# A change to a kernel

A Trainium2 kernel in Tile. Each change is traced through the code before it is run; then its result is given, and at the end why.

## The inputs

From the reference program:

~~~python
D_MODEL = 2048
BATCH = 1
SEQ = 256
DEPTH = 2
CHUNK = 64
N_A = DEPTH // 2
N_B = DEPTH - N_A
GDN_HEADS = 16
GDN_DK = 128
GDN_DV = 128
GDN_CONV = 4
GDN_QK_DIM = GDN_HEADS * GDN_DK
GDN_V_DIM = GDN_HEADS * GDN_DV
GDN_IN_DIM = 2 * GDN_QK_DIM + 2 * GDN_V_DIM + 2 * GDN_HEADS
DIFF_HEADS = 8
DIFF_DH = 128
DIFF_QK_DIM = DIFF_HEADS * 2 * DIFF_DH
DIFF_V_DIM = DIFF_HEADS * 2 * DIFF_DH
Q_BLOCK = 128
D_FF = 5632
FFN_CONV = 3
EPS = 1e-6
kernel_name = 'yoco_gdn_diffattn_convffn_trunk'
_drawn_inputs = setup_inputs
def setup_inputs(seed: int = 0) -> dict:
    key = jax.random.key(seed)
    ks = jax.random.split(key, 24)
    f32 = jnp.float32
    def dense(k, shape, fan_in):
        return jax.random.normal(k, shape, f32) * (fan_in ** -0.5)
    def gain(k, shape):
        return 1.0 + 0.02 * jax.random.normal(k, shape, f32)
    dt = jnp.exp(jax.random.uniform(ks[9], (N_A, GDN_HEADS), f32, math.log(1e-3), math.log(1e-1)))
    return {
        'x': jax.random.normal(ks[0], (BATCH, SEQ, D_MODEL), f32),
        'norm_mix_pre': gain(ks[1], (DEPTH, D_MODEL)),
        'norm_mix_post': gain(ks[2], (DEPTH, D_MODEL)),
        'norm_ffn_pre': gain(ks[3], (DEPTH, D_MODEL)),
        'norm_ffn_post': gain(ks[4], (DEPTH, D_MODEL)),
        'gdn_w_in': dense(ks[5], (N_A, D_MODEL, GDN_IN_DIM), D_MODEL),
        'gdn_conv_w': dense(ks[6], (N_A, GDN_CONV, 2 * GDN_QK_DIM + GDN_V_DIM), GDN_CONV),
        'gdn_a_log': jnp.log(jax.random.uniform(ks[7], (N_A, GDN_HEADS), f32, 1.0, 16.0)),
        'gdn_dt_bias': dt + jnp.log(-jnp.expm1(-dt)),
        'gdn_norm_w': gain(ks[8], (N_A, GDN_DV)),
        'gdn_w_out': dense(ks[10], (N_A, GDN_V_DIM, D_MODEL), GDN_V_DIM),
        'kv_norm_w': gain(ks[11], (D_MODEL,)),
        'w_kv': dense(ks[12], (D_MODEL, DIFF_QK_DIM + DIFF_V_DIM), D_MODEL),
        'diff_w_q': dense(ks[13], (N_B, D_MODEL, DIFF_QK_DIM), D_MODEL),
        'diff_lq1': 0.1 * jax.random.normal(ks[14], (N_B, DIFF_DH), f32),
        'diff_lk1': 0.1 * jax.random.normal(ks[15], (N_B, DIFF_DH), f32),
        'diff_lq2': 0.1 * jax.random.normal(ks[16], (N_B, DIFF_DH), f32),
        'diff_lk2': 0.1 * jax.random.normal(ks[17], (N_B, DIFF_DH), f32),
        'diff_subln_w': gain(ks[18], (N_B, 2 * DIFF_DH)),
        'diff_w_o': dense(ks[19], (N_B, DIFF_V_DIM, D_MODEL), DIFF_V_DIM),
        'ffn_w_up': dense(ks[20], (DEPTH, D_MODEL, 2 * D_FF), D_MODEL),
        'ffn_conv_w': dense(ks[21], (DEPTH, FFN_CONV, D_FF), FFN_CONV),
        'ffn_conv_b': 0.01 * jax.random.normal(ks[22], (DEPTH, D_FF), f32),
        'ffn_w_down': dense(ks[23], (DEPTH, D_FF, D_MODEL), D_FF),
    }
def setup_inputs(seed=0):
    import zlib
    import numpy as np
    out = dict(_drawn_inputs(seed))
    spreads = {}
    factors = {'norm_ffn_post': 3.147,
     'kv_norm_w': 13.01,
     'diff_subln_w': 41.512,
     'ffn_conv_b': 6.321,
     'diff_lq1': 2.889,
     'diff_lk1': 2.897}
    for name, (base, spread) in spreads.items():
        noise = np.random.default_rng([zlib.crc32(name.encode()), seed]).standard_normal(out[name].shape)
        drawn = base * np.exp(spread * noise) if base else spread * noise
        out[name] = __import__('jax').numpy.asarray(drawn.astype(out[name].dtype))
    for name, factor in factors.items():
        out[name] = (out[name] * factor).astype(out[name].dtype)
    return out
~~~

## The kernel

This version passes the check below. Parts that the changes do not touch are left out, as marked.

~~~python
import math
import numpy as np
import concourse.bass as bass
import concourse.tile as tile
from concourse import mybir
F32 = mybir.dt.float32
BF16 = mybir.dt.bfloat16
F32R = mybir.dt.float32r
AF = mybir.ActivationFunctionType
ALU = mybir.AluOpType
AX = mybir.AxisListType
P = 128
D = 2048
S = 256
KD = D // P
NH = 16
DFF = 5632
NF = DFF // P
AH = 8
EPS = 1e-6
RAW, HI, LO = 4, 4, 4
LAG = 1
AHEAD = 5
FLIP = 3
WARM = 8
# ... lines 26 to 33 stand in the diff
DRAM = bass.MemoryType.DRAM
def trunk(tc, a, out):
    nc = tc.nc
    with (
        tc.tile_pool(name="const", bufs=1) as cst,
        tc.tile_pool(name="stream", bufs=1) as stp,
        tc.tile_pool(name="big", bufs=15) as bigp,
# ... lines 41 to 43 left out
        tc.tile_pool(name="ax", bufs=4, space=PSUM) as axp,
# ... lines 45 to 47 left out
class Lazy:
    def __init__(self, trunk, name):
        self.trunk, self.name, self.tiles = trunk, name, {}
# ... lines 51 to 54 left out
class Blocks:
    def __init__(self, w, at):
        self.w, self.at = w, at
    def __getitem__(self, i):
        nb, kg = i
        c, k = self.at + 4 * nb, kg * 2 % 8
        return self.w[c:c + 4, kg // 4, :, k * P:(k + 2) * P].rearrange("c p w -> p c w")
class Split:
    def __init__(self, trunk, nk, name):
        self.trunk, self.name, self.nk, self.tiles = trunk, name, nk, {}
    def both(self, k):
        i = k // 4
        if i not in self.tiles:
            self.tiles[i] = self.trunk.q(f"{self.name}_{i}", F32R)
        b = (k % 4) * 512
        return self.tiles[i][:, b:b + 512]
    def hi(self, k):
        return self.both(k)[:, 0:256]
    def lo(self, k):
        return self.both(k)[:, 256:512]
# ... lines 75 to 86 stand in the diff
        return [self.q(f"{name}_{i}", dtype) for i in range(n)]
    def split(self, nk, name):
        return Split(self, nk, name)
    def ax(self, name):
        return self.axp.tile([P, 512], F32, tag="ax", name=name)
    def mm(self, name):
        return self.mmp.tile([P, 512], F32, tag="mm", name=name)
    def t(self, shape, name, tag, bufs=2, dtype=F32):
        return self.tmp.tile(shape, dtype, tag=tag, name=name, bufs=bufs)
    def constants(self):
        nc, cst, a = self.nc, self.cst, self.a
        self.ident = cst.tile([P, P], F32, name="ident")
# ... lines 99 to 139 left out
        self.subw = cst.tile([P, 2], F32, name="subw")
        nc.vector.tensor_scalar(self.subw, self.c["gates"][:, 2:4], 1.0 - LAMBDA_INIT, None, op0=ALU.mult)
    def rsqrt(self, dst, src, scale):
        nc = self.nc
        n = dst.free_size()
        nc.gpsimd.tensor_scalar(dst, src, scale, EPS, op0=ALU.mult, op1=ALU.add)
        nc.gpsimd.tensor_tensor(dst, dst, self.nhalf[:, :n], op=ALU.pow)
    def after_halves(self, n, fn):
        self.due.append([n, fn])
    def raw(self, src, name):
        raw = self.stp.tile([P, 1024], F32, tag="raw", bufs=RAW, name=f"raw_{name}")
# ... lines 151 to 153 left out
    def half(self, src, name, apart=False):
# ... lines 155 to 159 left out
        self.due = [d for d in self.due if d[0] >= 0]
        cut = 2 if self.ahead else 1
        raw = self.ahead.pop(0) if self.ahead else self.raw(src, name)
        if apart:
            x = self.q(f"held_{name}", F32R)
            hi, lo = x[:, 0:1024], x[:, 1024:2048]
        else:
            hi = self.stp.tile([P, 1024], F32R, tag="hi", bufs=HI, name=f"hi_{name}")
            lo = self.stp.tile([P, 1024], F32R, tag="lo", bufs=LO, name=f"lo_{name}")
# ... lines 169 to 173 left out
    def wstat(self, srcs, xT, name, early=0):
        nc = self.nc
        ps = [self.mm(f"ps_{name}_{i}") for i in range(len(srcs))]
        for hf in range(2):
            parts = [self.half(src[hf], f"{name}_{i}_{hf}") for i, src in enumerate(srcs)]
            ks = range(hf * 8, hf * 8 + 8)
            todo = [(k, tt) for tt in range(2) for k in ks if k < early] + [(k, None) for k in ks if k >= early]
            for k, tt in todo:
                w = slice(k % 8 * P, (k % 8 + 1) * P)
                for o, (hi, lo) in zip(ps, parts):
                    x, to = xT.both(k), o
                    if tt is not None:
                        x, to = (y.rearrange("p (a t) -> p a t", a=2)[:, :, tt * P:(tt + 1) * P] for y in (x, to))
                        lx, lt = x[:, 0, :], to[:, 1, :]
                    else:
# ... lines 189 to 201 stand in the diff
    def add_halves(self, dst, ps, name, rows=slice(0, P), scaled=True):
        nc = self.nc
        c = self.t([P, S], f"c_{name}", "c256")
        nc.scalar.copy(c[rows], ps[rows, 256:512])
        nc.vector.tensor_tensor(dst, ps[rows, 0:256], c[rows], op=ALU.add)
        if scaled:
            nc.vector.tensor_tensor(dst, dst, self.rb[rows], op=ALU.mult)
    def xstat(self, src, nk, xT, evac, name, ahead=0):
        for nb in range(4):
            ps = [self.mm(f"ps_{name}_{nb}_{tt}") for tt in range(2)]
            n = nk // 2
            late = ahead if nb == 3 else 0
# ... lines 214 to 233 left out
        for nb in range(4):
# ... lines 235 to 243 left out
    def xstat_piece(self, ps, xT, tt, held, nk, blocks=False):
        nc = self.nc
        for kg, (hi, lo) in held:
            for kk in range(2):
# ... lines 248 to 253 left out
                xh, xl = xT.lhs(k, tt)
# ... lines 255 to 257 left out
    def square(self, tt, q):
        junk = self.t([P, 512], "jk", "junk", dtype=BF16)
# ... lines 260 to 265 stand in the diff
    def pair(self, name):
        return [self.ax(f"{name}_{i}") for i in range(2)]
    def enter_first(self):
        wi, xT, name, keep = self.entry
# ... lines 270 to 285 left out
    def enter(self):
        nc = self.nc
        wi, xT, name, keep = self.entry
# ... lines 289 to 291 left out
            def first(i):
                if i < 4 and i * 4 >= split:
                    quads[i] = self.pair(f"tr_{name}_{i}")
                    for j in range(4):
                        self.flip(quads[i][j % 2], j // 2 * S, i * 4 + j, 0)
# ... lines 297 to 337 left out
        for tt in range(2):
# ... lines 339 to 341 left out
        self.rb = self.t([P, S], f"rb_{name}", "rb", bufs=1)
        nc.vector.tensor_copy(self.rb, pb[:, 0:256])
    def put(self, xT, k, src, wi, tt=None):
        nc = self.nc
        w = self.c["cols"][:, wi, k:k + 1]
        hi, lo = xT.hi(k), xT.lo(k)
        if tt is not None:
            hi, lo = (x[:, tt * P:(tt + 1) * P] for x in (hi, lo))
        nc.scalar.activation(hi, src, AF.Copy, scale=w)
        nc.vector.scalar_tensor_tensor(lo, src, w, hi.bitcast(F32), op0=ALU.mult, op1=ALU.subtract)
# ... lines 352 to 354 left out
        self.after_halves(WP_AFTER, lambda wp=self.wp: self.nc.sync.dma_start(wp, self.a["post"][which:which + 1, :].partition_broadcast(P)))
# ... lines 356 to 358 left out
        junk = self.t([P, 512], f"jp_{nb}_{tt}", "junk", dtype=BF16)
        nc.scalar.activation(junk, ps, AF.Square, accum_out=self.ssp[:, tt, nb:nb + 1])
# ... lines 361 to 378 left out
    def gdn(self):
# ... lines 380 to 383 left out
        xT = self.split(KD, "xT_in")
        first = [a["w_in"][64], a["w_in"][16], a["w_in"][17]]
        def load(q):
            sl = slice(q * 512, (q + 1) * 512)
# ... lines 388 to 390 left out
        for _ in range(WARM):
            nc.tensor.matmul(warm[:, 0:P], self.ones, self.ones, start=True, stop=True)
        self.ahead = [self.raw(None, f"first{i}") for i in range(3)]
# ... lines 394 to 403 left out
        gate, *ks = self.wstat(first, xT, "in")
        ma1 = self.qs(4, "ma1")
        ma2 = self.qs(2, "ma2")
        szt = self.qs(2, "sz")
# ... lines 408 to 450 stand in the diff
        units = self.q("units")
        pt = self.ax("cT_ps")
        nc.tensor.transpose(pt[0:32, 0:P], cc.rearrange("p a h -> p (a h)"), self.ident)
        cT = self.t([32, P], "cT", "jq")
        nc.vector.tensor_copy(cT, pt[0:32, 0:P])
        fl = lambda x: x.rearrange("p a h -> p (a h)")
        for p in range(2):
# ... lines 458 to 501 stand in the diff
    def key_products(self, h, K, MA1, MA2, g):
        nc = self.nc
        k, m1, m2 = K[h], MA1[h], MA2[h]
        pp = self.ax(f"kk_{h}")
        nc.tensor.matmul(pp[:, 0:S], k[:, 0:P], k, start=True, stop=True)
        nc.tensor.matmul(pp[:, S:384], k[:, P:S], k[:, P:S], start=True, stop=True)
        for p, at in ((0, 0), (1, S)):
            junk = self.t([P, P], f"jd{h}", "jd")
# ... lines 510 to 529 stand in the diff
        self.add_halves(s, ps, f"qkv{ct}")
        w = self.c["gconv"]
        y = self.t([P, S], f"y{ct}", "y256")
        nc.scalar.activation(y, s, AF.Copy, scale=w[:, ct, 3:4])
        for j in (1, 2, 3):
            nc.vector.scalar_tensor_tensor(y[:, j:S], s[:, 0:S - j], w[:, ct, 3 - j:4 - j], y[:, j:S], op0=ALU.mult, op1=ALU.add)
        nc.scalar.activation(dst, y, AF.Silu)
    def gates_and_decays(self, ps, ma1, ma2, szt):
# ... lines 538 to 540 left out
        after, upto = szt[0][:, 1024:1152], szt[0][:, 1152:1280]
# ... lines 542 to 549 left out
        w1, w2, ee, z = (szt[0][:, i * S:(i + 1) * S] for i in range(4))
        bg = self.t([P, S], "ba_bg", "y256")
        nc.gpsimd.memset(bg, 0.0)
        B = slice(0, 16)
        nc.scalar.activation(bg[B], s[B], AF.Exp, scale=-1.0)
        nc.vector.tensor_scalar(bg[B], bg[B], 1.0, None, op0=ALU.add)
# ... lines 556 to 562 stand in the diff
        nc.vector.tensor_tensor(w1[A], w1[A], xa[A], op=ALU.min)
        nc.scalar.activation(ee[A], w1[A], AF.Exp)
        nc.scalar.activation(nA[A], g[A, 1:2], AF.Exp)
        nc.vector.tensor_scalar(w1[A], ee[A], 1.0, None, op0=ALU.add)
        nc.scalar.activation(w2[A], w1[A], AF.Ln)
        nc.vector.tensor_scalar(w1[A], w1[A], -1.0, None, op0=ALU.add)
        nc.vector.tensor_scalar(z[A], w1[A], 0.0, None, op0=ALU.is_equal)
        nc.vector.tensor_tensor(w1[A], w1[A], z[A], op=ALU.add)
        nc.vector.tensor_tensor(w2[A], w2[A], z[A], op=ALU.add)
        nc.vector.reciprocal(w1[A], w1[A])
        nc.vector.tensor_tensor(w2[A], w2[A], w1[A], op=ALU.mult)
# ... lines 574 to 586 stand in the diff
                o = (q % 2) * 1024 + p * 512
                m = szt[1][:, o:o + 512].rearrange("p (h i) -> p h i", h=4)
                nc.vector.tensor_tensor(
                    m, upto.unsqueeze(1).to_broadcast([P, 4, P]),
                    bgT[:, p, 32 + q * 4:36 + q * 4].unsqueeze(2).to_broadcast([P, 4, P]), op=ALU.mult)
                gm.append(m)
# ... lines 593 to 600 left out
            m1 = ma1[q].rearrange("p (h a i) -> p h a i", h=4, a=2)[:, :, 1, :]
            m2 = ma2[q // 2].rearrange("p (h a i) -> p h a i", h=8, a=2)[:, (q % 2) * 4:(q % 2) * 4 + 4, 1, :]
            nc.scalar.activation(m1[:, :, 0:P], v(d1), AF.Exp)
            nc.scalar.activation(m2, v(d2), AF.Exp)
            for j in range(4):
                h = q * 4 + j
# ... lines 607 to 613 stand in the diff
            m = ms[grp * 4 // n].rearrange("p (h a i) -> p h a i", h=n, a=2)
            h0 = grp * 4 % n
            for b in range(4):
                bs = slice(b * 32, (b + 1) * 32)
                u = (p * 4 + b) * NH + grp * 4
                self.nc.gpsimd.dma_start(self.um[u:u + 4].rearrange("h j i -> j h i"), m[bs, h0:h0 + 4, 0, bs])
    def eliminate(self, cT, T128, room):
        nc, um, uc, ut, un = self.nc, self.um, self.uc, self.ut, self.un
# ... lines 622 to 630 left out
        nc.gpsimd.tensor_tensor(m, m, cu.unsqueeze(1).to_broadcast([P, 32, 32]), op=ALU.mult)
        for k in range(31):
            n, w = 31 - k, k + 1
            pr = self.t([P, n, w], f"pr{k}", "junk")
            nc.gpsimd.tensor_tensor(
                pr, m[:, k, k + 1:32].unsqueeze(2).to_broadcast([P, n, w]),
                tu[:, k, 0:w].unsqueeze(1).to_broadcast([P, n, w]), op=ALU.mult)
            nc.gpsimd.tensor_tensor(tu[:, k + 1:32, 0:w], tu[:, k + 1:32, 0:w], pr, op=ALU.subtract)
# ... lines 639 to 743 stand in the diff
        self.enter()
        w = self.c["fconv"]
        hT = self.split(NF, f"hT{l}")
        tiles = self.wstats(a[f"w_up{l}"], xT, SIDE, f"up{l}")
        for f in range(NF):
            s = self.t([P, S], f"gs{l}_{f}", "s256")
            self.add_halves(s, next(tiles), f"g{l}_{f}")
            y = self.t([P, S], f"gy{l}_{f}", "y256")
            nc.vector.tensor_scalar(y, s, w[:, l, f, 2:3], w[:, l, f, 3:4], op0=ALU.mult, op1=ALU.add)
# ... lines 753 to 759 stand in the diff
            nc.vector.tensor_tensor(hT.lo(f), u, hT.hi(f).bitcast(F32), op=ALU.subtract)
        self.begin_post(1 + 2 * l, f"f{l}")
        if l == 0:
            self.entry = (2, self.split(KD, "xT_q"), "at", Lazy(self, "hT_kv"))
        self.xstat(a[f"w_dn{l}"], NF, hT, self.evac_post, f"d{l}", ahead=AHEAD)
    def attention(self):
# ... lines 766 to 769 left out
        kq = [kqt[c // 4][:, (c % 4) * 512:(c % 4 + 1) * 512].rearrange("p (a t) -> p a t", a=2) for c in range(2 * AH)]
        for c, ps in enumerate(self.wstats(a["w_q"], xq, SIDE, "aq")):
            self.add_halves(kq[c][:, 1, :], ps, f"aq{c}")
        xkv = self.split(KD, "xT_kv")
        for k in range(KD):
# ... lines 775 to 792 stand in the diff
        self.xstat(a["w_o"], KD, oT, self.evac_post, "ao", ahead=AHEAD)
    def weights_of(self, h, kq, aT):
# ... lines 795 to 805 stand in the diff
            mx = self.t([P, 2], f"mx{c}", "mx2")
            pr = self.t([P, 384], f"pr{c}", "xx", bufs=3)
            for i, sl in enumerate(parts):
                nc.vector.tensor_reduce(mx[:, i:i + 1], s[:, sl], axis=AX.X, op=ALU.max, negate=True)
            for i, sl in enumerate(parts):
                nc.scalar.activation(pr[:, sl], s[:, sl], AF.Exp, bias=mx[:, i:i + 1], accum_out=rs[:, m, i:i + 1])
# ... lines 812 to 853 stand in the diff
        self.h = self.resp.tile([P, 2, D], F32, name="h")
        self.gdn()
        self.ffn(0)
        self.attention()
        self.last = True
        self.ffn(1)
        for tt in range(2):
            for q in range(4):
                if tt == 1:
                    self.update(1, q * 512, 512)
                sl = slice(q * 512, (q + 1) * 512)
# ... lines 865 to 873 left out
def _layout(i):
    f = np.float32
    w_in = np.zeros((D, 65 * P), f)
# ... lines 877 to 879 left out
    cols = np.zeros((P, 6, KD), f)
# ... lines 881 to 930 left out
~~~

## The check

Each version is built for the chip and then run in the instruction-level simulator with its race detector on. The run must end, and the outputs must be finite and agree with the reference within bounds. A version can fail by a data race, a semaphore race, a deadlock, NaN or inf, wrong values, a read of memory that it has not written, or a refusal by the build. The simulator fills memory that was never written with NaN and refuses most reads of bytes that still belong to an earlier tile. Tile gives a tile its slot at its first write; tiles of one tag take their slots in the order in which the code first writes them, while other ready work may be reordered; a deadlock over slots is found when the kernel is built.

## Change 1, to the kernel above

~~~diff
--- before.py
+++ after.py
@@ -26,8 +26,7 @@
 EARLY = 8
 SIDE = 2
 WP_AFTER = 7
-KEY_LAG, MERGE_AT, HOME_AT = 8, 11, 8
-SMALL = 4
+BACK_AT, HOME_AT = 11, 8
 NEG = -1.0e30
 LAMBDA_INIT = 0.8 - 0.6 * math.exp(-0.3)
 PSUM = bass.MemoryType.PSUM
@@ -75,12 +74,67 @@
     def lhs(self, k, tt):
         x = self.both(k)
         return x[:, tt * P:(tt + 1) * P], x[:, 256 + tt * P:256 + (tt + 1) * P]
+class Heads:
+    DEPTH = 6
+    def __init__(self, trunk, MA1, MA2, T128, negc, rb, rq, SZ, oT, room):
+        self.k, self.nc = trunk, trunk.nc
+        self.MA1, self.MA2, self.T128, self.negc, self.rb, self.rq = MA1, MA2, T128, negc, rb, rq
+        self.SZ, self.oT, self.room = SZ, oT, room
+        self.under_way = [None] * self.DEPTH
+    def step(self, new):
+        self.under_way = [{"h": new[0], "vT": new[1]} if new else None] + self.under_way[:-1]
+        at = [x for x in enumerate(self.under_way) if x[1]]
+        if not at:
+            return
+        ps = [self.k.ax(f"px{at[0][1]['h']}_{i}") for i in range(3)]
+        room = [ps[0][:, 0:256], ps[0][:, 256:384], ps[0][:, 384:512], ps[1][:, 256:384], ps[1][:, 0:256], ps[2][:, 0:256]]
+        for i, x in reversed(at):
+            (self.turn, self.first, self.across, self.second, self.outputs, self.finish)[i](x, room[i])
+    def turn(self, x, c):
+        nc, h = self.nc, x["h"]
+        x["vs"], x["x"] = self.room[h % 4], self.room[4 + h % 4]
+        for p in range(2):
+            nc.tensor.transpose(c[:, p * P:(p + 1) * P], x["vT"][:, p * P:(p + 1) * P], self.k.ident)
+        for p in range(2):
+            nc.vector.tensor_scalar(x["vs"][:, p, :], c[:, p * P:(p + 1) * P], self.rb[:, p, h:h + 1], None, op0=ALU.mult)
+    def first(self, x, c):
+        self.nc.tensor.matmul(c, self.T128[0][:, x["h"], :], x["vs"][:, 0, :], start=True, stop=True)
+        self.nc.scalar.copy(x["x"][:, 0, :], c)
+    def across(self, x, c):
+        h, v = x["h"], x["vs"][:, 1, :]
+        self.nc.tensor.matmul(c, self.MA1[h][:, 0, P:S], x["x"][:, 0, :], start=True, stop=True)
+        self.nc.vector.scalar_tensor_tensor(v, c, self.negc[:, 1, h:h + 1], v, op0=ALU.mult, op1=ALU.add)
+    def second(self, x, c):
+        self.nc.tensor.matmul(c, self.T128[1][:, x["h"], :], x["vs"][:, 1, :], start=True, stop=True)
+        self.nc.scalar.copy(x["x"][:, 1, :], c)
+    def outputs(self, x, c):
+        nc, k, h = self.nc, self.k, x["h"]
+        po = [c[:, p * P:(p + 1) * P] for p in range(2)]
+        nc.tensor.matmul(po[0], self.MA1[h][:, 1, 0:P], x["x"][:, 0, :], start=True, stop=True)
+        nc.tensor.matmul(po[1], self.MA1[h][:, 1, P:S], x["x"][:, 0, :], start=True, stop=False)
+        nc.tensor.matmul(po[1], self.MA2[h][:, 1, :], x["x"][:, 1, :], start=False, stop=True)
+        ss = k.t([P, 2], f"os{h}", "os2", bufs=4)
+        ro = k.t([P, 2], f"or{h}", "or2", bufs=4)
+        on = x["on"] = k.t([P, 2, P], f"on{h}", "on")
+        for p in range(2):
+            nc.scalar.activation(on[:, p, :], po[p], AF.Square, scale=self.rq[:, p, h:h + 1], accum_out=ss[:, p:p + 1])
+        k.rsqrt(ro, ss, 1.0 / P)
+        nc.gpsimd.tensor_tensor(ro, ro, self.rq[:, :, h], op=ALU.mult)
+        for p in range(2):
+            nc.vector.scalar_tensor_tensor(on[:, p, :], po[p], ro[:, p:p + 1], self.SZ[h][p], op0=ALU.mult, op1=ALU.mult)
+    def finish(self, x, c):
+        nc, h, w = self.nc, x["h"], self.k.c["cols"][:, 4, 0:1]
+        for p in range(2):
+            nc.tensor.transpose(c[:, p * P:(p + 1) * P], x["on"][:, p, :], self.k.ident)
+        hi, lo = self.oT.hi(h), self.oT.lo(h)
+        nc.scalar.activation(hi, c, AF.Copy, scale=w)
+        nc.vector.scalar_tensor_tensor(lo, c, w, hi.bitcast(F32), op0=ALU.mult, op1=ALU.subtract)
 class Trunk:
     def __init__(self, nc, tc, a, out, cst, stp, bigp, resp, tmp, mmp, axp, scr):
         self.nc, self.tc, self.a, self.out = nc, tc, a, out
         self.cst, self.stp, self.bigp, self.resp, self.tmp = cst, stp, bigp, resp, tmp
         self.mmp, self.axp, self.scr = mmp, axp, scr
-        self.due, self.ahead, self.side = [], [], []
+        self.due, self.ahead = [], []
     def q(self, name, dtype=F32):
         return self.bigp.tile([P, 2048], dtype, tag="R", name=name)
     def qs(self, n, name, dtype=F32):
@@ -189,13 +243,9 @@
                         lx, lt = xT.hi(k), o[:, 256:512]
                     nc.tensor.matmul(to, hi[:, w], x, start=(k == 0 and tt != 1), stop=False)
                     nc.tensor.matmul(lt, lo[:, w], lx, start=False, stop=(k == KD - 1))
-                self.beside()
         return ps
-    def beside(self):
-        if self.side:
-            self.side.pop(0)()
-    def wstats(self, srcs, xT, first, name):
-        for o in self.wstat([srcs[i] for i in range(first)], xT, f"{name}_f", EARLY):
+    def wstats(self, srcs, xT, first, name, early=EARLY):
+        for o in self.wstat([srcs[i] for i in range(first)], xT, f"{name}_f", early):
             yield o
         for i in range(first, srcs.shape[0]):
             yield self.wstat([srcs[i]], xT, f"{name}_{i}")[0]
@@ -260,6 +310,8 @@
         self.nc.scalar.activation(junk, self.h[:, tt, q * 512:(q + 1) * 512], AF.Square, accum_out=self.ssh[:, tt, q:q + 1])
     def flip(self, ps, at, k, tt):
         self.nc.tensor.transpose(ps[:, at:at + P], self.h[:, tt, k * P:(k + 1) * P], self.ident)
+    def pe_in_order(self):
+        return self.tc.manual_schedule(engines={mybir.EngineType.PE})
     def in_order(self):
         E = mybir.EngineType
         return self.tc.manual_schedule(engines={E.PE, E.DVE, E.Activation})
@@ -408,43 +460,42 @@
         MA1 = [ma1[h // 4].rearrange("p (h a i) -> p h a i", h=4, a=2)[:, h % 4] for h in range(NH)]
         MA2 = [ma2[h // 8].rearrange("p (h a i) -> p h a i", h=8, a=2)[:, h % 8] for h in range(NH)]
         SZ = [[szt[tt][:, h * P:(h + 1) * P] for tt in range(2)] for h in range(NH)]
-        beta = self.gates_and_decays(gate, ma1, ma2, szt)
+        with self.pe_in_order():
+            self.gdn_heads(gate, ks, xT, ma1, ma2, szt, MA1, MA2, SZ)
+    def gdn_heads(self, gate, ks, xT, ma1, ma2, szt, MA1, MA2, SZ):
+        nc, a = self.nc, self.a
+        bg, decays = self.gates_and_decays(gate, ma1, ma2, szt)
         g = {n: self.cst.tile([P, 2, NH], F32, name=n) for n in ("ssk", "ssq", "cc", "negc", "rbt", "rq")}
         dram = lambda n, shape: self.scr.tile(shape, F32, name=n)
         self.um, self.uc = dram("um_d", [P, 32, 32]), dram("uc_d", [P, 32])
         self.ut, self.un = dram("ut_d", [P, 32, 32]), dram("un_d", [P, 32, 32])
         K = [self.h[:, h // 8, (h % 8) * S:(h % 8 + 1) * S] for h in range(NH)]
-        late = []
-        def lagging(lag, most, fn, *args):
-            late.append((fn, args))
-            for _ in range(most):
-                if len(late) > lag:
-                    f, x = late.pop(0)
-                    f(*x)
-        def drain():
-            while late:
-                f, x = late.pop(0)
-                f(*x)
-        def key_products(h):
-            self.key_products(h, K, MA1, MA2, g)
-            if h % 4 == 3:
-                self.units_out(h // 4, ma1, ma2)
+        def key_group(*heads):
+            for h in heads:
+                self.key_products(h, K, MA1, MA2, g)
+                if h % 4 == 3:
+                    self.units_out(h // 4, ma1, ma2)
         r = self.r
         def evac_z(nb, tt, ps):
             nc.scalar.activation(szt[tt][:, nb * 512:(nb + 1) * 512], ps, AF.Silu, scale=r[:, tt:tt + 1])
         z = self.xstat_steps(Blocks(a["w_in"], 48), KD, xT, evac_z, "z")
+        groups = {(7, 0): bg, (8, 0): lambda: decays(0), (8, 1): lambda: decays(1), (9, 0): lambda: decays(2), (9, 1): lambda: decays(3)}
+        for i, hs in enumerate(((0, 1, 2), (3, 4, 5), (6, 7, 8), (9, 10, 11), (12, 13))):
+            groups[10 + i, 1] = lambda hs=hs: key_group(*hs)
         for h in range(NH):
             if h >= len(ks):
                 ks.append(self.wstat([a["w_in"][16 + h]], xT, f"k{h}")[0])
             self.conv_silu(K[h], ks[h], 16 + h)
-            lagging(max(1, min(KEY_LAG, 2 * (NH - 1 - h))), 3, key_products, h)
+            groups.get((h, 0), lambda: None)()
             if h >= NH // 2:
                 next(z)
-        drain()
+            groups.get((h, 1), lambda: None)()
+        q0 = self.wstat([a["w_in"][0]], xT, "q0")[0]
+        key_group(14, 15)
         cc, negc, rb, rq = g["cc"], g["negc"], g["rbt"], g["rq"]
         nc.vector.tensor_scalar(cc, g["ssk"], EPS, None, op0=ALU.add)
         nc.vector.reciprocal(cc, cc)
-        nc.vector.tensor_tensor(cc, cc, beta, op=ALU.mult)
+        nc.vector.tensor_tensor(cc, cc, bg.beta, op=ALU.mult)
         nc.vector.tensor_scalar(negc, cc, -1.0, None, op0=ALU.mult)
         t128 = self.qs(2, "t128")
         T128 = [t.rearrange("p (h i) -> p h i", h=NH) for t in t128]
@@ -458,44 +509,52 @@
             nc.gpsimd.dma_start(
                 self.uc[p * 64:(p + 1) * 64].rearrange("(b h) i -> h b i", b=4),
                 cT[p * NH:(p + 1) * NH].rearrange("h (b i) -> h b i", b=4))
-        self.eliminate(cT, T128, units)
+        back = self.eliminate(cT, T128, units)
         self.rsqrt(fl(rb), fl(g["ssk"]), 1.0)
-        nc.gpsimd.tensor_tensor(rb, rb, beta, op=ALU.mult)
+        nc.gpsimd.tensor_tensor(rb, rb, bg.beta, op=ALU.mult)
+        merge = self.merge(ma1, ma2, cc, T128, units)
+        late = []
         for h in range(NH):
-            if h == MERGE_AT:
-                self.merge(ma1, ma2, cc, T128, units)
-            ps = self.wstat([a["w_in"][h]], xT, f"q{h}")[0]
-            qT = self.t([P, S], f"qT{h}", "vT", bufs=3)
+            if h == BACK_AT:
+                back[0]()
+                self.after_halves(2, back[1])
+            ps = self.wstat([a["w_in"][h]], xT, f"q{h}")[0] if h > 0 else q0
+            qT = self.t([P, S], f"qT{h}", "vT", bufs=4)
             self.conv_silu(qT, ps, h)
-            lagging(LAG, 1, self.query_products, h, qT, K, MA1, MA2, g)
-            for _ in range(2 - h % 2):
+            next(z)
+            if len(late) == 2:
+                self.query_products(late, K, MA1, MA2, g)
+                late = []
+            late.append((h, qT))
+            if h > BACK_AT + 1:
+                next(merge)
+            if h % 2 == 0:
                 next(z)
         for _ in z:
             pass
         oT = self.split(KD, "oT_gdn")
-        vs, heads = [], []
+        room = [self.h[:, 1, i * S:(i + 1) * S].rearrange("p (a d) -> p a d", a=2) for i in range(8)]
+        pipe = Heads(self, MA1, MA2, T128, negc, rb, rq, SZ, oT, room)
         for h in range(NH):
             ps = self.wstat([a["w_in"][32 + h]], xT, f"v{h}")[0]
+            vT = self.t([P, S], f"vT{h}", "vT", bufs=4)
+            self.conv_silu(vT, ps, 32 + h)
             if h == 0:
-                drain()
+                self.query_products(late, K, MA1, MA2, g)
+                for _ in merge:
+                    pass
                 self.rsqrt(fl(rq), fl(g["ssq"]), 1.0)
                 nc.gpsimd.tensor_scalar(rq, rq, P ** -0.5, None, op0=ALU.mult)
-                assert not self.side
-            vT = self.t([P, S], f"vT{h}", "vT", bufs=3)
-            self.conv_silu(vT, ps, 32 + h)
-            vs.append((h, vT))
-            if len(vs) > 1:
-                heads.append(self.head(*vs.pop(0), MA1, MA2, T128, negc, rb, rq))
-            if len(heads) > 1:
-                self.head_end(*heads.pop(0), SZ, oT)
+            else:
+                pipe.step(last)
+            last = (h, vT)
             if h == HOME_AT:
-                for tt in range(2):
-                    for q in range(4):
-                        self.after_halves(tt * 8 + q * 2, lambda tt=tt, sl=slice(q * 512, (q + 1) * 512): nc.sync.dma_start(
-                            self.h[:, tt, sl], a["x"][tt * P:(tt + 1) * P, sl]))
-        heads.append(self.head(*vs.pop(0), MA1, MA2, T128, negc, rb, rq))
-        for i, x in enumerate(heads):
-            self.after_halves(1 + 2 * i, lambda x=x: self.head_end(*x, SZ, oT))
+                for q in range(4):
+                    self.after_halves(q * 2, lambda sl=slice(q * 512, (q + 1) * 512): nc.sync.dma_start(self.h[:, 0, sl], a["x"][0:P, sl]))
+        for q in range(4):
+            self.after_halves(10 + q * 2, lambda sl=slice(q * 512, (q + 1) * 512): nc.sync.dma_start(self.h[:, 1, sl], a["x"][P:S, sl]))
+        for i in range(pipe.DEPTH):
+            self.after_halves(1 + i, lambda x=last if i == 0 else None: pipe.step(x))
         self.begin_post(0, "gdn")
         self.entry = (1, self.split(KD, "xT_f0"), "f0", None)
         self.xstat(a["w_out"], KD, oT, self.evac_post, "wo", ahead=AHEAD)
@@ -510,20 +569,24 @@
             nc.vector.scalar_tensor_tensor(junk, pp[:, at:at + P], 1.0, self.ident, op0=ALU.mult, op1=ALU.mult, accum_out=g["ssk"][:, p, h:h + 1])
         nc.vector.tensor_tensor(m1[:, 0, :], pp[:, 0:S], m1[:, 1, :], op=ALU.mult)
         nc.vector.tensor_tensor(m2[:, 0, :], pp[:, S:384], m2[:, 1, :], op=ALU.mult)
-    def query_products(self, h, q, K, MA1, MA2, g):
-        nc = self.nc
-        k, m1, m2 = K[h], MA1[h], MA2[h]
-        pp = self.ax(f"kq_{h}")
-        nc.tensor.matmul(pp[:, 0:S], k[:, 0:P], q, start=True, stop=True)
-        nc.tensor.matmul(pp[:, S:384], k[:, P:S], q[:, P:S], start=True, stop=True)
-        pq = self.ax(f"qt_{h}")
-        for p in range(2):
-            qt = pq[:, p * P:(p + 1) * P]
-            nc.tensor.transpose(qt, q[:, p * P:(p + 1) * P], self.ident)
-            junk = self.t([P, P], f"jq{h}{p}", "jq")
-            nc.scalar.activation(junk, qt, AF.Square, accum_out=g["ssq"][:, p, h:h + 1])
-        nc.vector.tensor_tensor(m1[:, 1, :], pp[:, 0:S], m1[:, 1, :], op=ALU.mult)
-        nc.vector.tensor_tensor(m2[:, 1, :], pp[:, S:384], m2[:, 1, :], op=ALU.mult)
+    def query_products(self, heads, K, MA1, MA2, g):
+        nc = self.nc
+        pq = self.ax(f"qt_{heads[0][0]}")
+        pps = []
+        for i, (h, q) in enumerate(heads):
+            k, pp = K[h], self.ax(f"kq_{h}")
+            nc.tensor.matmul(pp[:, 0:S], k[:, 0:P], q, start=True, stop=True)
+            nc.tensor.matmul(pp[:, S:384], k[:, P:S], q[:, P:S], start=True, stop=True)
+            for p in range(2):
+                nc.tensor.transpose(pq[:, i * S + p * P:i * S + (p + 1) * P], q[:, p * P:(p + 1) * P], self.ident)
+            pps.append(pp)
+        for i, ((h, q), pp) in enumerate(zip(heads, pps)):
+            m1, m2 = MA1[h], MA2[h]
+            nc.vector.tensor_tensor(m1[:, 1, :], pp[:, 0:S], m1[:, 1, :], op=ALU.mult)
+            nc.vector.tensor_tensor(m2[:, 1, :], pp[:, S:384], m2[:, 1, :], op=ALU.mult)
+            for p in range(2):
+                junk = self.t([P, P], f"jq{h}{p}", "jq")
+                nc.scalar.activation(junk, pq[:, i * S + p * P:i * S + (p + 1) * P], AF.Square, accum_out=g["ssq"][:, p, h:h + 1])
     def conv_silu(self, dst, ps, ct):
         nc = self.nc
         s = self.t([P, S], f"s{ct}", "s256")
@@ -556,7 +619,7 @@
         nc.vector.reciprocal(bg[B], bg[B])
         A = slice(32, 48)
         g = self.c["gates"]
-        xa = self.t([P, S], "ba_xa", "vT", bufs=3)
+        xa = self.t([P, S], "ba_xa", "vT", bufs=4)
         nA = self.t([P, 1], "ba_nA", "sm1", bufs=4)
         nc.vector.tensor_scalar(xa[A], s[A], g[A, 0:1], None, op0=ALU.add)
         nc.vector.tensor_scalar(w1[A], xa[A], -1.0, None, op0=ALU.mult)
@@ -574,13 +637,15 @@
         nc.vector.tensor_tensor(w2[A], w2[A], ee[A], op=ALU.mult)
         nc.vector.scalar_tensor_tensor(w2[A], xa[A], 0.0, w2[A], op0=ALU.max, op1=ALU.add)
         nc.vector.tensor_scalar(bg[A], w2[A], nA[A], -1.0, op0=ALU.mult, op1=ALU.mult)
-        pt = self.ax("bgT_ps")
-        for p in range(2):
-            nc.tensor.transpose(pt[:, p * 64:(p + 1) * 64], bg[0:64, p * P:(p + 1) * P], self.ident[0:64, 0:64])
         bgT = self.cst.tile([P, 2, 64], F32, name="bgT")
-        nc.vector.tensor_copy(bgT, pt[:, 0:128].rearrange("p (a c) -> p a c", a=2))
+        def turn():
+            pt = self.ax("bgT_ps")
+            for p in range(2):
+                nc.tensor.transpose(pt[:, p * 64:(p + 1) * 64], bg[0:64, p * P:(p + 1) * P], self.ident[0:64, 0:64])
+            nc.vector.tensor_copy(bgT, pt[:, 0:128].rearrange("p (a c) -> p a c", a=2))
+        turn.beta = bgT[:, :, 0:NH]
         sfx = self.t([P, NH], "sfx", "sfx", bufs=1)
-        for q in range(4):
+        def decays(q):
             hs = slice(q * 4, (q + 1) * 4)
             gm = []
             for p in range(2):
@@ -607,7 +672,7 @@
                 nc.scalar.activation(m1[:, j, P:S], d3[:, j * P:(j + 1) * P], AF.Exp, bias=sfx[:, h:h + 1])
             for m in (m1[:, :, 0:P], m2):
                 nc.gpsimd.affine_select(out=m, in_=m, compare_op=ALU.is_ge, fill=0.0, base=0, pattern=[[0, 4], [1, P]], channel_multiplier=-1)
-        return bgT[:, :, 0:NH]
+        return turn, decays
     def units_out(self, grp, ma1, ma2):
         for p, ms in ((0, ma1), (1, ma2)):
             n = NH // len(ms)
@@ -639,105 +704,66 @@
         nc.gpsimd.tensor_copy(m, tu.rearrange("p i c -> p c i"))
         nc.gpsimd.dma_start(ut, m)
         nc.gpsimd.dma_start(un, tu)
-        for p in range(2):
+        def back(p):
             for b in range(4):
                 u = slice((p * 4 + b) * NH, (p * 4 + b + 1) * NH)
                 bs = slice(b * 32, (b + 1) * 32)
-                nc.gpsimd.dma_start(T128[p][bs, :, bs], ut[u].rearrange("h c i -> c h i"))
+                nc.sync.dma_start(T128[p][bs, :, bs], ut[u].rearrange("h c i -> c h i"))
                 if b < 3:
                     o = (b * 32 + 64) % 128
-                    nc.gpsimd.dma_start(T128[p][bs, :, o:o + 32], un[u].rearrange("h i c -> i h c"))
+                    nc.sync.dma_start(T128[p][bs, :, o:o + 32], un[u].rearrange("h i c -> i h c"))
+        return lambda: back(0), lambda: back(1)
     def merge(self, ma1, ma2, cc, T128, room):
         nc = self.nc
         def mt(p, h):
             ms = (ma1, ma2)[p]
             n = NH // len(ms)
             return ms[h // n].rearrange("p (h a i) -> p h a i", h=n, a=2)[:, h % n, 0, :]
-        todo = self.side
-        def small(fns):
-            for i in range(0, len(fns), SMALL):
-                todo.append(lambda part=fns[i:i + SMALL]: [f() for f in part])
         def prod(o, x, y):
-            return lambda: nc.tensor.matmul(o(), x(), y(), start=True, stop=True)
-        def quarters(p):
+            nc.tensor.matmul(o, x, y, start=True, stop=True)
+        A, B = (slice(0, 32), slice(64, 96)), (slice(32, 64), slice(96, 128))
+        quarters = []
+        for p in range(2):
             t = T128[p]
-            box = {}
-            def begin():
-                box[1] = self.ax(f"iw{p}").rearrange("p (h i) -> p h i", h=NH)
-                box[2] = self.ax(f"ix{p}").rearrange("p (h i) -> p h i", h=NH)
-            todo.append(begin)
+            w1 = self.ax(f"iw{p}").rearrange("p (h i) -> p h i", h=NH)
+            for h in range(NH):
+                for a, b, o in ((A[0], B[0], 64), (A[1], B[1], 0)):
+                    prod(w1[b, h, :], mt(p, h)[a, b], t[a, h, o:o + 32])
             ws = room[:, p * 512:(p + 1) * 512].rearrange("p (h i) -> p h i", h=NH)
-            A, B = (slice(0, 32), slice(64, 96)), (slice(32, 64), slice(96, 128))
-            small([
-                prod(lambda b=b, h=h: box[1][b, h, :], lambda a=a, b=b, h=h: mt(p, h)[a, b], lambda a=a, h=h, o=o: t[a, h, o:o + 32])
-                for h in range(NH) for a, b, o in ((A[0], B[0], 64), (A[1], B[1], 0))])
-            def scaled():
-                for b in B:
-                    nc.vector.tensor_tensor(ws[b], box[1][b], cc[b, p, :].unsqueeze(2).to_broadcast([32, NH, 32]), op=ALU.mult)
-            todo.append(scaled)
-            small([
-                prod(lambda a=a, h=h: box[2][a, h, :], lambda b=b, h=h: ws[b, h, :], lambda b=b, h=h: t[b, h, b])
-                for h in range(NH) for a, b in zip(A, B)] + [
-                prod(lambda h=h: box[2][B[0], h, :], lambda h=h: t[B[0], h, B[0]], lambda h=h: ws[B[0], h, :]) for h in range(NH)])
-            def placed():
+            for b in B:
+                nc.vector.tensor_tensor(ws[b], w1[b], cc[b, p, :].unsqueeze(2).to_broadcast([32, NH, 32]), op=ALU.mult)
+            quarters.append(ws)
+        yield
+        for p, ws in enumerate(quarters):
+            t = T128[p]
+            w2 = self.ax(f"ix{p}").rearrange("p (h i) -> p h i", h=NH)
+            for h in range(NH):
                 for a, b in zip(A, B):
-                    nc.vector.tensor_scalar(t[a, :, b], box[2][a], -1.0, None, op0=ALU.mult)
-                nc.vector.tensor_scalar(t[B[0], :, 64:96], box[2][B[0]], -1.0, None, op0=ALU.mult)
-                nc.gpsimd.memset(t[A[1], :, 0:32], 0.0)
-            todo.append(placed)
-        def halves(p, i):
-            t = T128[p]
-            a, b, hs, box = slice(0, 64), slice(64, 128), slice(i * 8, (i + 1) * 8), {}
-            def begin():
-                box[0] = self.ax(f"iy{p}{i}").rearrange("p (h i) -> p h i", h=8)
-            todo.append(begin)
-            ws = room[:, 1024 + i * 512:1536 + i * 512].rearrange("p (h i) -> p h i", h=8)
-            small([prod(lambda h=h: box[0][b, h, :], lambda h=h: mt(p, i * 8 + h)[a, b], lambda h=h: t[a, i * 8 + h, b]) for h in range(8)])
-            todo.append(lambda: nc.vector.tensor_tensor(ws[b], box[0][b], cc[b, p, hs].unsqueeze(2).to_broadcast([64, 8, 64]), op=ALU.mult))
-            small([prod(lambda h=h: box[0][a, h, :], lambda h=h: ws[b, h, :], lambda h=h: t[b, i * 8 + h, b]) for h in range(8)])
-            todo.append(lambda: nc.vector.tensor_scalar(t[a, hs, b], box[0][a], -1.0, None, op0=ALU.mult))
-        quarters(0)
-        quarters(1)
+                    prod(w2[a, h, :], ws[b, h, :], t[b, h, b])
+            for h in range(NH):
+                prod(w2[B[0], h, :], t[B[0], h, B[0]], ws[B[0], h, :])
+            for a, b in zip(A, B):
+                nc.vector.tensor_scalar(t[a, :, b], w2[a], -1.0, None, op0=ALU.mult)
+            nc.vector.tensor_scalar(t[B[0], :, 64:96], w2[B[0]], -1.0, None, op0=ALU.mult)
+            nc.gpsimd.memset(t[A[1], :, 0:32], 0.0)
+        yield
+        a, b = slice(0, 64), slice(64, 128)
+        halves = []
         for p in range(2):
             for i in range(2):
-                halves(p, i)
-    def head(self, h, vT, MA1, MA2, T128, negc, rb, rq):
-        nc = self.nc
-        px = self.ax(f"px{h}")
-        c = [px[:, i * P:(i + 1) * P] for i in range(4)]
-        vs = self.t([P, 2, P], f"vs{h}", "vs")
-        x = self.t([P, 2, P], f"x{h}", "xx", bufs=3)
-        for p in range(2):
-            nc.tensor.transpose(c[p], vT[:, p * P:(p + 1) * P], self.ident)
-        for p in range(2):
-            nc.vector.tensor_scalar(vs[:, p, :], c[p], rb[:, p, h:h + 1], None, op0=ALU.mult)
-        nc.tensor.matmul(c[2], T128[0][:, h, :], vs[:, 0, :], start=True, stop=True)
-        nc.scalar.copy(x[:, 0, :], c[2])
-        nc.tensor.matmul(c[3], MA1[h][:, 0, P:S], x[:, 0, :], start=True, stop=True)
-        nc.vector.scalar_tensor_tensor(vs[:, 1, :], c[3], negc[:, 1, h:h + 1], vs[:, 1, :], op0=ALU.mult, op1=ALU.add)
-        nc.tensor.matmul(c[2], T128[1][:, h, :], vs[:, 1, :], start=True, stop=True)
-        nc.scalar.copy(x[:, 1, :], c[2])
-        po = px[:, 0:S].rearrange("p (a d) -> p a d", a=2)
-        nc.tensor.matmul(po[:, 0, :], MA1[h][:, 1, 0:P], x[:, 0, :], start=True, stop=True)
-        nc.tensor.matmul(po[:, 1, :], MA1[h][:, 1, P:S], x[:, 0, :], start=True, stop=False)
-        nc.tensor.matmul(po[:, 1, :], MA2[h][:, 1, :], x[:, 1, :], start=False, stop=True)
-        ss = self.t([P, 2], f"os{h}", "os2", bufs=4)
-        ro = self.t([P, 2], f"or{h}", "or2", bufs=4)
-        on = self.t([P, 2, P], f"on{h}", "on")
-        for p in range(2):
-            nc.scalar.activation(on[:, p, :], po[:, p, :], AF.Square, scale=rq[:, p, h:h + 1], accum_out=ss[:, p:p + 1])
-        self.rsqrt(ro, ss, 1.0 / P)
-        nc.gpsimd.tensor_tensor(ro, ro, rq[:, :, h], op=ALU.mult)
-        return h, px, po, on, ro
-    def head_end(self, h, px, po, on, ro, SZ, oT):
-        nc = self.nc
-        for p in range(2):
-            nc.vector.scalar_tensor_tensor(on[:, p, :], po[:, p, :], ro[:, p:p + 1], SZ[h][p], op0=ALU.mult, op1=ALU.mult)
-        for p in range(2):
-            nc.tensor.transpose(px[:, 256 + p * P:256 + (p + 1) * P], on[:, p, :], self.ident)
-        w = self.c["cols"][:, 4, 0:1]
-        nc.scalar.activation(oT.hi(h), px[:, 256:512], AF.Copy, scale=w)
-        nc.vector.scalar_tensor_tensor(oT.lo(h), px[:, 256:512], w, oT.hi(h).bitcast(F32), op0=ALU.mult, op1=ALU.subtract)
+                t, hs, at = T128[p], slice(i * 8, (i + 1) * 8), (2 * p + i) * 512
+                w = self.ax(f"iy{p}{i}").rearrange("p (h i) -> p h i", h=8)
+                for h in range(8):
+                    prod(w[b, h, :], mt(p, i * 8 + h)[a, b], t[a, i * 8 + h, b])
+                ws = room[:, at:at + 512].rearrange("p (h i) -> p h i", h=8)
+                nc.vector.tensor_tensor(ws[b], w[b], cc[b, p, hs].unsqueeze(2).to_broadcast([64, 8, 64]), op=ALU.mult)
+                halves.append((t, hs, ws, w, i))
+        yield
+        for t, hs, ws, w, i in halves:
+            for h in range(8):
+                prod(w[a, h, :], ws[b, h, :], t[b, i * 8 + h, b])
+            nc.vector.tensor_scalar(t[a, hs, b], w[a], -1.0, None, op0=ALU.mult)
+        yield
     def ffn(self, l):
         nc, a = self.nc, self.a
         xT = self.entry[1]
@@ -753,7 +779,7 @@
             for j in (1, 2):
                 nc.vector.scalar_tensor_tensor(y[:, j:S], s[:, 0:S - j], w[:, l, f, 2 - j:3 - j], y[:, j:S], op0=ALU.mult, op1=ALU.add)
             nc.scalar.activation(y, y, AF.Silu)
-            u = self.t([P, S], f"u{l}_{f}", "vT", bufs=3)
+            u = self.t([P, S], f"u{l}_{f}", "vT", bufs=4)
             self.add_halves(u, next(tiles), f"u{l}_{f}")
             nc.vector.tensor_tensor(u, u, y, op=ALU.mult)
             nc.scalar.copy(hT.hi(f), u)
@@ -775,18 +801,30 @@
             self.put(xkv, k, hT[k // 8][:, (k % 8) * S:(k % 8 + 1) * S], 5)
         at = self.qs(2, "aT")
         aT = [at[h // 4][:, (h % 4) * 384:(h % 4 + 1) * 384] for h in range(AH)]
-        for c, ps in enumerate(self.wstats(a["w_k"], xkv, 1, "ak")):
+        with self.pe_in_order():
+            self.attend_all(kq, xkv, aT)
+    def attend_all(self, kq, xkv, aT):
+        nc, a = self.nc, self.a
+        turn = lambda: None
+        for c, ps in enumerate(self.wstats(a["w_k"], xkv, 1, "ak", 0)):
             self.add_halves(kq[c][:, 0, :], ps, f"ak{c}")
-            if c % 2 == 1:
-                self.after_halves(2, lambda h=c // 2: self.weights_of(h, kq, aT[h]))
+            if c % 2 == 0 and c > 0:
+                turn()
+                turn = self.weights_of(c // 2 - 1, kq, aT[c // 2 - 1])
         vt = self.qs(2, "va")
         oT = self.split(KD, "oT_at")
         r = self.r
+        def last_weights():
+            turn()
+            ends.append(self.weights_of(AH - 1, kq, aT[AH - 1]))
         def evac_v(nb, tt, ps):
             nc.vector.tensor_scalar(vt[tt][:, nb * 512:(nb + 1) * 512], ps, r[:, tt:tt + 1], None, op0=ALU.mult)
             if tt == 1:
-                for h in (2 * nb, 2 * nb + 1):
-                    self.attend(h, vt, aT[h], oT)
+                self.after_halves(2, lambda hs=(2 * nb, 2 * nb + 1): ends.append(self.attend(hs, vt, aT, oT)))
+                self.after_halves(4, lambda: ends.pop(0)())
+        ends = []
+        self.after_halves(1, last_weights)
+        self.after_halves(4, lambda: ends.pop(0)())
         self.xstat(a["w_v"], KD, xkv, evac_v, "av")
         self.begin_post(2, "at")
         self.entry = (3, self.split(KD, "xT_f1"), "f1", None)
@@ -795,11 +833,14 @@
         nc = self.nc
         parts = (slice(0, P), slice(P, 384))
         pm, rs = [], self.t([P, 2, 2], f"rs{h}", "rs4")
-        for m in range(2):
-            c = 2 * h + m
+        scores = []
+        for c in (2 * h, 2 * h + 1):
             ps = self.ax(f"sc{c}")
             nc.tensor.matmul(ps[:, 0:P], kq[c][:, 1, 0:P], kq[c][:, 0, 0:P], start=True, stop=True)
             nc.tensor.matmul(ps[:, P:384], kq[c][:, 1, P:S], kq[c][:, 0, :], start=True, stop=True)
+            scores.append(ps)
+        for m, ps in enumerate(scores):
+            c = 2 * h + m
             s = self.t([P, 384], f"sm{c}", "vs")
             for sl, mask in ((parts[0], self.amask[:, P:S]), (parts[1], self.amask)):
                 nc.vector.scalar_tensor_tensor(s[:, sl], ps[:, sl], P ** -0.5, mask, op0=ALU.mult, op1=ALU.add)
@@ -812,42 +853,52 @@
             pm.append(pr)
         nc.vector.reciprocal(rs, rs)
         nc.vector.tensor_scalar(rs[:, 1, :], rs[:, 1, :], self.lam, None, op0=ALU.mult)
-        pt = self.ax(f"at{h}")
         for i, sl in enumerate(parts):
             nc.vector.tensor_scalar(pm[1][:, sl], pm[1][:, sl], rs[:, 1, i:i + 1], None, op0=ALU.mult)
             nc.vector.scalar_tensor_tensor(pm[0][:, sl], pm[0][:, sl], rs[:, 0, i:i + 1], pm[1][:, sl], op0=ALU.mult, op1=ALU.subtract)
-        for j in range(3):
-            nc.tensor.transpose(pt[:, j * P:(j + 1) * P], pm[0][:, j * P:(j + 1) * P], self.ident)
-        nc.scalar.copy(aT, pt[:, 0:384])
-    def attend(self, h, vt, aT, oT):
-        nc = self.nc
-        es = slice(h * 256, (h + 1) * 256)
-        po = self.ax(f"po{h}").rearrange("p (t e) -> p t e", t=2)
-        nc.tensor.matmul(po[:, 0, :], aT[:, 0:P], vt[0][:, es], start=True, stop=True)
-        nc.tensor.matmul(po[:, 1, :], aT[:, P:S], vt[0][:, es], start=True, stop=False)
-        nc.tensor.matmul(po[:, 1, :], aT[:, S:384], vt[1][:, es], start=False, stop=True)
-        ss = self.t([P, 2], f"as{h}", "os2", bufs=4)
-        ro = self.t([P, 2], f"ar{h}", "or2", bufs=4)
-        on = self.t([P, 2, 256], f"aon{h}", "on")
-        for tt in range(2):
-            nc.scalar.activation(on[:, tt, :], po[:, tt, :], AF.Square, accum_out=ss[:, tt:tt + 1])
-        self.rsqrt(ro, ss, 1.0 / 256)
-        self.after_halves(3, lambda: self.attend_end(h, po, on, ro, oT))
-    def attend_end(self, h, po, on, ro, oT):
-        nc = self.nc
-        for tt in range(2):
-            nc.vector.tensor_scalar(on[:, tt, :], po[:, tt, :], ro[:, tt:tt + 1], None, op0=ALU.mult)
-        pt = self.ax(f"aot{h}")
-        for e in range(2):
+        def turn():
+            pt = self.ax(f"at{h}")
+            for j in range(3):
+                nc.tensor.transpose(pt[:, j * P:(j + 1) * P], pm[0][:, j * P:(j + 1) * P], self.ident)
+            nc.scalar.copy(aT, pt[:, 0:384])
+        return turn
+    def attend(self, hs, vt, aT, oT):
+        nc = self.nc
+        outs = []
+        for h in hs:
+            es = slice(h * 256, (h + 1) * 256)
+            po = self.ax(f"po{h}").rearrange("p (t e) -> p t e", t=2)
+            nc.tensor.matmul(po[:, 0, :], aT[h][:, 0:P], vt[0][:, es], start=True, stop=True)
+            nc.tensor.matmul(po[:, 1, :], aT[h][:, P:S], vt[0][:, es], start=True, stop=False)
+            nc.tensor.matmul(po[:, 1, :], aT[h][:, S:384], vt[1][:, es], start=False, stop=True)
+            outs.append(po)
+        ons = []
+        for h, po in zip(hs, outs):
+            ss = self.t([P, 2], f"as{h}", "os2", bufs=4)
+            ro = self.t([P, 2], f"ar{h}", "or2", bufs=4)
+            on = self.t([P, 2, 256], f"aon{h}", "on")
             for tt in range(2):
-                b = e * 256 + tt * P
-                nc.tensor.transpose(pt[:, b:b + P], on[:, tt, e * P:(e + 1) * P], self.ident)
-        for e in range(2):
-            k = 2 * h + e
-            w = self.subw[:, e:e + 1]
-            hi, lo = oT.hi(k), oT.lo(k)
-            nc.scalar.activation(hi, pt[:, e * 256:(e + 1) * 256], AF.Copy, scale=w)
-            nc.vector.scalar_tensor_tensor(lo, pt[:, e * 256:(e + 1) * 256], w, hi.bitcast(F32), op0=ALU.mult, op1=ALU.subtract)
+                nc.scalar.activation(on[:, tt, :], po[:, tt, :], AF.Square, accum_out=ss[:, tt:tt + 1])
+            self.rsqrt(ro, ss, 1.0 / 256)
+            for tt in range(2):
+                nc.vector.tensor_scalar(on[:, tt, :], po[:, tt, :], ro[:, tt:tt + 1], None, op0=ALU.mult)
+            ons.append(on)
+        def end():
+            pts = []
+            for h, on in zip(hs, ons):
+                pt = self.ax(f"aot{h}")
+                for e in range(2):
+                    for tt in range(2):
+                        b = e * 256 + tt * P
+                        nc.tensor.transpose(pt[:, b:b + P], on[:, tt, e * P:(e + 1) * P], self.ident)
+                pts.append(pt)
+            for h, pt in zip(hs, pts):
+                for e in range(2):
+                    k, w = 2 * h + e, self.subw[:, e:e + 1]
+                    hi, lo = oT.hi(k), oT.lo(k)
+                    nc.scalar.activation(hi, pt[:, e * 256:(e + 1) * 256], AF.Copy, scale=w)
+                    nc.vector.scalar_tensor_tensor(lo, pt[:, e * 256:(e + 1) * 256], w, hi.bitcast(F32), op0=ALU.mult, op1=ALU.subtract)
+        return end
     def run(self):
         nc = self.nc
         self.last = False
~~~

### Trace

1. The diff, in order.
   - Constants: `BACK_AT, HOME_AT = 11, 8`; `KEY_LAG`, `MERGE_AT` and `SMALL` go.
   - New class `Heads`: a six-stage pipe, three "ax" tiles per step, scratch in `room` views of `self.h[:, 1]`.
   - `side`/`beside` go; `wstats` gains `early`.
   - New `pe_in_order`: a manual schedule on PE only.
   - `gdn` runs `gdn_heads` inside `pe_in_order`; key, query and merge work is called at fixed heads.
   - `query_products` takes pairs: one `pq` and two `pp` from "ax". Tag "vT" goes to 4 bufs.
   - `gates_and_decays` returns `turn, decays`. `eliminate` returns two closures of `nc.sync` DMAs.
   - `merge` becomes a generator with "ax" tiles `iw`, `ix`, `iy`.
   - Attention is split into `weights_of`/`turn` and `attend`/`end`, also inside `pe_in_order`.

2. `Heads.step` banks. The order is `reversed(at)`: `finish` in `ps[2]`, `outputs` in `ps[1][:, 0:256]`, `second` in `ps[1][:, 256:384]`, `across` in `ps[0][:, 384:512]`, `first` in `ps[0][:, 256:384]`, `turn` in `ps[0][:, 0:256]`. Could a start flag cut an open group? The Trainium skill's PSUM page states that a first matmul clears the written bits of the whole bank in its quadrants. The only open group is `po[1]`, whose two matmuls are adjacent; `second` starts in that bank after the stop. This closes, given PE in order.

3. `Heads` scratch. `vs` is `room[h % 4]`, and `x` is `room[4 + h % 4]`. Head h writes `vs` at its stage 0 and last reads it at stage 3; head h+4 writes it at relative step 4. `x` is written at stages 1 and 3 and last read at stage 4 (`outputs`); head h+4 writes it at relative step 5. These are views of `self.h[:, 1]`, where K[8..15] lived. The last reader of K is `query_products` for heads 14 and 15, called at v0 before any `pipe.step`. No overlap is found.

4. Home loads. `self.h[:, 0]` is reloaded from head 8 on, when K[0..7] is finished with. `self.h[:, 1]` is loaded at delays 10 to 16, and the pipe's last six steps are at delays 1 to 6. The pipe finishes head 15 at the sixth tail step, since `DEPTH` is 6 and `last` enters in the first. This closes.

5. Gates. `bg` keeps a slot of tag "y256" (default `bufs=2`) from `gates_and_decays` to `turn` at (7, 0). `conv_silu` for K0 to K7 also uses "y256", which leaves it one slot, released after each Silu. No PE instruction comes between that would hold it. `decays(0..3)` runs at (8, 0) to (9, 1); `evac_z` writes columns 0:512 of `szt` for nb 0 only after a number of z steps. The z count is 8 + 16 + 8 = 32 `next` calls, which fits four blocks of eight steps, so the first evacuation comes well after (9, 1). The body of `xstat_steps` is left out.

6. `back`. It moves from gpsimd to `nc.sync`; the access patterns are unchanged, plain copies between a DRAM tile and `T128`. The Trainium skill places plain DMAs on that queue. `back(0)` is called at h = 11, `back(1)` two halves later; the first `next(merge)` is at h = 13. Reads of `T128` therefore follow its writes in program order, and Tile tracks the dependencies.

7. `late` and `merge` in the query loop, run by hand.
   - h = 0: `late` = [0]. h = 1: [0, 1]. h = 2: `len(late) == 2`, so heads 0 and 1 are processed, then [2]. This repeats for every even h.
   - h = 14: heads 12 and 13 are processed, `late` = [14]. h = 15: length 1, nothing processed, `late` = [14, 15].
   - `if h > BACK_AT + 1: next(merge)` holds for h > 12: at 13, 14 and 15, so three calls.
   - Call 1 runs to the first `yield`: tiles `iw0`, `iw1`, each read by DVE and then dead. Call 2: `ix0`, `ix1`, likewise dead after the `tensor_scalar`s. Call 3 runs the loop over p and i and takes `iy00`, `iy01`, `iy10`, `iy11`, then yields.

8. Who still needs the `iy` tiles after call 3? `halves.append((t, hs, ws, w, i))` keeps `w`. After the third yield, `prod(w[a, h, :], ws[b, h, :], t[b, i * 8 + h, b])` writes the upper half of each, and DVE then reads `w[a]`. So none of the four can be released before that fourth phase. The pool line is `tc.tile_pool(name="ax", bufs=4, space=PSUM)`, and `ax()` uses the single tag "ax". Four tiles occupy all four slots.

9. What comes next on PE? `wstat` v0 uses PSUM tiles from `self.mm`, as far as printed, and `conv_silu` needs no "ax". Then, at h == 0:
   `self.query_products(late, K, MA1, MA2, g)`
   `for _ in merge: pass`
   `late` holds heads 14 and 15, so the call takes `kq_14`, `qt_14` and `kq_15` from "ax". The first PE instruction is `nc.tensor.matmul(pp[:, 0:S], k[:, 0:P], q, ...)`, the first write of `kq_14`, and needs a fifth slot. Could the fourth merge phase go ahead to free one? Its matmuls stand after this matmul in program order, and the region lies in `with self.pe_in_order():`, which schedules PE by hand in the written order. The `iy` tiles wait for phase 4, phase 4 waits on PE behind `kq_14`, and `kq_14` waits for an `iy` slot. The cycle is closed.

10. Does an earlier point of the loop block the same way? At h = 14 `query_products` for 12 and 13 comes before `next(merge)`, and the `iw` tiles of h = 13 need only DVE. At h = 15 `query_products` is not called, and `iy11` needs the fourth slot, free once `ix` is read. So the first blocked point is at v0.

11. Attention, briefly. `weights_of` takes two score tiles; `turn`, one; `attend`, two; `end`, two. Each is released by ACT or DVE without a later PE write, so none holds four slots over a yield. `pr` has three slots of "xx", and `turn` of the previous head comes before the next pair. `on` keeps two slots until `end`, which is queued before the next `attend`. No fault is found there.

12. Weighing. The cycle in step 9 depends on no data and no timing: four held tiles, four slots, and a PE order that puts the fifth tile's first write before their last accesses. The only assumption is that the manual PE schedule keeps the written order, as its name and use say. The forecast is a slot deadlock, found when the kernel is built, before any numerical result exists.

Verdict before the run: it deadlocks (chance of passing: 6 in 100).

### Result

The version deadlocked.

~~~text
DeadlockException: Deadlock detected!
Tile kq_14_3564 (needed by I-3565, InstMatmult from kernel.py::578) is waiting for a slot of tag 'ax' of pool 'ax' (bufs=4); all of that tag's slots are held by iy00_3466, iy01_3476, iy10_3486, iy11_3496.
Tile hi_v3_0_0_3758 (needed by I-3760, InstTensorCopy from kernel.py::225) is waiting for a slot of tag 'hi' of pool 'stream' (bufs=4); all of that tag's slots are held by hi_v1_0_0_3628, hi_v1_0_1_3650, hi_v2_0_0_3692, hi_v2_0_1_3714.
Tile raw_v5_0_0_3894 (needed by I-3895, InstDMACopy from kernel.py::206) is waiting for a slot of tag 'raw' of pool 'stream' (bufs=4); all of that tag's slots are held by raw_v3_0_0_3756, raw_v3_0_1_3778, raw_v4_0_0_3824, raw_v4_0_1_3846.
If the tiles on a line above must be live at the same time, raise bufs= for their tag or give some of them another tag.
  line 979, in kernel: nc = build(arrays)
  line 973, in build: with tile.TileContext(nc, schedule_with_timeline_sim=True) as tc, tc.manual_schedule(engines={mybir.EngineType.SP}):
~~~

## Trying a fix

Step 9 of the trace found this fault. The first line of the message matches it: kq_14 waits for tag 'ax' while iy00, iy01, iy10 and iy11 hold all 4 slots. The hi_v3 and raw_v5 lines are loads held up behind it. The repair must run the fourth merge phase before kq_14.

~~~diff
--- before.py
+++ after.py
@@ -541,7 +541,7 @@
             self.conv_silu(vT, ps, 32 + h)
             if h == 0:
-                self.query_products(late, K, MA1, MA2, g)
                 for _ in merge:
                     pass
+                self.query_products(late, K, MA1, MA2, g)
                 self.rsqrt(fl(rq), fl(g["ssq"]), 1.0)
                 nc.gpsimd.tensor_scalar(rq, rq, P ** -0.5, None, op0=ALU.mult)
~~~

The fourth phase takes no new "ax" tile, so its products and DVE reads release all four iy tiles before kq_14, qt_14 and kq_15 ask for three slots. It shares no bytes with query_products, which writes plane 1 of MA1 and MA2 while merge reads plane 0; K is still read before pipe.step. The risk is a second fault in the six-stage pipe, its tail outside pe_in_order, or attention, none of which the failed build got through. Chance of passing: 72 in 100.

The patched version passed the check.

The pass confirms that running the fourth phase first cures the slot cycle and that no second fault stood behind it; the patched version was not run on a chip. Only the query products of heads 14 and 15 move, behind that phase on PE. Calling them at head 15, before the third `next(merge)`, is another place, untested, so "must run the fourth merge phase before kq_14" is stricter than the slot count asks. The tail of the pipe is not outside `pe_in_order`: its steps run from `after_halves` during the `w_out` call of `xstat`, which stands in `gdn_heads`, inside that region. "The hi_v3 and raw_v5 lines are loads": the `hi_v3` instruction is an `InstTensorCopy`; only `raw_v5`'s is a DMA.

## Why change 1 failed

A slot of tag "ax" comes free only after its tile's last access, and `pe_in_order` keeps PE in the written order, so a tile paused at a `yield` must not need PE work written after the next request for its slot. The rule is in the code, and both runs bear it out. In the kernel before the change, `halves` finished each `iy` tile before the next began.

On a chip. The build stops while the instructions are being ordered, so no program exists and nothing reaches a chip.

The trace in hindsight. Steps 7 to 9 decided it, and they hold: the three `next(merge)` calls, the tiles kept across the yield and the PE order are as recounted there.

Step 12 left one assumption, that the manual schedule keeps the written PE order; both results agree with it. Step 5 rested partly on the left-out body of `xstat_steps`, and step 6 on the left-out countdown behind `after_halves`. The failing run tests neither. The patched version keeps the calls of steps 2 to 6 and 11, so its pass supports them.

To carry over. When a generator of PSUM work is paused at a `yield` under a fixed PE order, count the tiles of the tag still needed after the yield, and check that each use of that tag written before the generator resumes fits in the remaining slots.
